# A change to a kernel

A Trainium2 kernel in Tile. Each change is traced through the code before it is run; then its result is given, and at the end why.

## The reference

~~~python
import jax, jax.numpy as jnp
from jax import lax
import numpy as np
D_MODEL = 1024
BATCH = 1
SEQ = 2048
DEPTH = 2
CHUNK = 64
MIX_WIDTH = D_MODEL
ATT_HEADS = 8
ATT_HEAD_DIM = 64
ATT_WIDTH = ATT_HEADS * ATT_HEAD_DIM
LEFT_CHUNKS = 8
BAND = (LEFT_CHUNKS + 1) * CHUNK
REL_CLIP = 256
RET_HEADS = 4
RET_HEAD_DIM = 128
RET_WIDTH = RET_HEADS * RET_HEAD_DIM
SPLIT_WIDTHS = (ATT_WIDTH, ATT_WIDTH, ATT_WIDTH, ATT_WIDTH,
                RET_WIDTH, RET_WIDTH, RET_WIDTH, RET_WIDTH)
IN_WIDTH = sum(SPLIT_WIDTHS)
EPS = 1e-6
ROPE_BASE = 10000.0
NEG_INF = -1e30
kernel_name = "hybrid_chunked_attn_retention"
def rms_norm(x, gain=None):
    xf = x.astype(jnp.float32)
    y = xf * lax.rsqrt(jnp.mean(xf * xf, axis=-1, keepdims=True) + EPS)
    if gain is not None:
        y = y * gain.astype(jnp.float32)
    return y.astype(x.dtype)
def rotary_tables(positions, dim):
    inv_freq = 1.0 / (ROPE_BASE ** jnp.linspace(0.0, 1.0, dim // 2, dtype=jnp.float32))
    ang = positions.astype(jnp.float32)[:, None] * inv_freq[None, :]
    return jnp.cos(ang), jnp.sin(ang)
def apply_rotary(t, cos, sin):
    t1, t2 = jnp.split(t, 2, axis=-1)
    c = cos[None, :, None, :]
    s = sin[None, :, None, :]
    return jnp.concatenate([t1 * c - t2 * s, t1 * s + t2 * c], axis=-1)
def chunked_rel_attention(q, k, v, rel_bias):
    b, s, h, dh = q.shape
    nc = s // CHUNK
    qc = q.astype(jnp.float32).reshape(b, nc, CHUNK, h, dh)
    pad = ((0, 0), (LEFT_CHUNKS * CHUNK, 0), (0, 0), (0, 0))
    kp = jnp.pad(k.astype(jnp.float32), pad).reshape(b, nc + LEFT_CHUNKS, CHUNK, h, dh)
    vp = jnp.pad(v.astype(jnp.float32), pad).reshape(b, nc + LEFT_CHUNKS, CHUNK, h, dh)
    kb = jnp.concatenate([kp[:, j:j + nc] for j in range(LEFT_CHUNKS + 1)], axis=2)
    vb = jnp.concatenate([vp[:, j:j + nc] for j in range(LEFT_CHUNKS + 1)], axis=2)
    scores = jnp.einsum("bnqhd,bnkhd->bnhqk", qc, kb) * (dh ** -0.5)
    q_off = jnp.arange(CHUNK)[:, None] + LEFT_CHUNKS * CHUNK
    k_off = jnp.arange(BAND)[None, :]
    dist = q_off - k_off
    bias = rel_bias.astype(jnp.float32)[:, jnp.clip(dist, -REL_CLIP, REL_CLIP) + REL_CLIP]
    key_pos = (jnp.arange(nc)[:, None] - LEFT_CHUNKS) * CHUNK + k_off
    valid = (key_pos >= 0)[None, :, None, None, :]
    scores = jnp.where(valid, scores + bias[None, None], NEG_INF)
    p = jax.nn.softmax(scores, axis=-1)
    out = jnp.einsum("bnhqk,bnkhd->bnqhd", p, vb)
    return out.reshape(b, s, h * dh)
def chunkwise_retention(q, k, v, cos, sin):
    b, s, h, dk = q.shape
    dv = v.shape[-1]
    nc = s // CHUNK
    q = apply_rotary(q.astype(jnp.float32), cos, sin)
    k = apply_rotary(k.astype(jnp.float32), cos, sin) * (dk ** -0.5)
    v = v.astype(jnp.float32)
    log_g = jnp.log1p(-jnp.exp2(-5.0 - jnp.arange(h, dtype=jnp.float32)))
    idx = jnp.arange(CHUNK, dtype=jnp.float32)
    intra_decay = jnp.exp(jnp.abs(idx[:, None] - idx[None, :])[None] * log_g[:, None, None])
    k_decay = jnp.exp((CHUNK - 1 - idx)[None, :] * log_g[:, None])
    q_decay = jnp.exp((idx + 1.0)[None, :] * log_g[:, None])
    chunk_decay = jnp.exp(CHUNK * log_g)
    qc = q.reshape(b, nc, CHUNK, h, dk)
    kc = k.reshape(b, nc, CHUNK, h, dk)
    vc = v.reshape(b, nc, CHUNK, h, dv)
    att = jnp.einsum("bnihd,bnjhd->bnhij", qc, kc) * intra_decay[None, None]
    o_intra = jnp.einsum("bnhij,bnjhe->bnihe", att, vc)
    kv = jnp.einsum("bnjhd,hj,bnjhe->bnhde", kc, k_decay, vc)
    def step(state, kv_n):
        return state * chunk_decay[None, :, None, None] + kv_n, state
    _, states = lax.scan(step, jnp.zeros((b, h, dk, dv), jnp.float32), jnp.moveaxis(kv, 1, 0))
    states = jnp.moveaxis(states, 0, 1)
    o_inter = jnp.einsum("bnihd,hi,bnhde->bnihe", qc, q_decay, states)
    o = rms_norm(o_intra + o_inter)
    return o.reshape(b, s, h * dv)
def hybrid_layer(x, norm_gain, w_in, w_out, rel_bias, cos, sin):
    b, s, _ = x.shape
    hn = rms_norm(x, norm_gain)
    proj = hn @ w_in.astype(hn.dtype)
    cuts = list(np.cumsum(SPLIT_WIDTHS)[:-1])
    aq, ak, av, ag, rq, rk, rv, rg = jnp.split(proj, cuts, axis=-1)
    ya = chunked_rel_attention(aq.reshape(b, s, ATT_HEADS, ATT_HEAD_DIM),
                               ak.reshape(b, s, ATT_HEADS, ATT_HEAD_DIM),
                               av.reshape(b, s, ATT_HEADS, ATT_HEAD_DIM), rel_bias)
    yr = chunkwise_retention(rq.reshape(b, s, RET_HEADS, RET_HEAD_DIM),
                             rk.reshape(b, s, RET_HEADS, RET_HEAD_DIM),
                             rv.reshape(b, s, RET_HEADS, RET_HEAD_DIM), cos, sin)
    y = jnp.concatenate([ya * jax.nn.silu(ag.astype(jnp.float32)),
                         yr * jax.nn.silu(rg.astype(jnp.float32))], axis=-1).astype(x.dtype)
    return x + y @ w_out.astype(x.dtype)
def setup_inputs(seed: int = 0) -> dict:
    key = jax.random.key(seed)
    kx, kg, ki, ko, kb, kf = jax.random.split(key, 6)
    x = jax.random.normal(kx, (BATCH, SEQ, D_MODEL), jnp.float32)
    positions = jnp.arange(SEQ, dtype=jnp.int32)
    norm_gain = 1.0 + 0.02 * jax.random.normal(kg, (DEPTH, D_MODEL), jnp.float32)
    w_in = jax.random.normal(ki, (DEPTH, D_MODEL, IN_WIDTH), jnp.float32) * D_MODEL ** -0.5
    w_out = jax.random.normal(ko, (DEPTH, MIX_WIDTH, D_MODEL), jnp.float32) * MIX_WIDTH ** -0.5
    rel_bias = 0.1 * jax.random.normal(kb, (DEPTH, ATT_HEADS, 2 * REL_CLIP + 1), jnp.float32)
    final_gain = 1.0 + 0.02 * jax.random.normal(kf, (D_MODEL,), jnp.float32)
    return {"x": x, "positions": positions, "norm_gain": norm_gain, "w_in": w_in,
            "w_out": w_out, "rel_bias": rel_bias, "final_gain": final_gain}
def reference(x, positions, norm_gain, w_in, w_out, rel_bias, final_gain):
    cos, sin = rotary_tables(positions, RET_HEAD_DIM)
    for layer in range(DEPTH):
        x = hybrid_layer(x, norm_gain[layer], w_in[layer], w_out[layer], rel_bias[layer], cos, sin)
    return rms_norm(x, final_gain)
_drawn_inputs = setup_inputs
def setup_inputs(seed=0):
    import zlib
    import numpy as np
    out = dict(_drawn_inputs(seed))
    spreads = {}
    factors = {'rel_bias': 8.0, 'final_gain': 2.703}
    for name, (base, spread) in spreads.items():
        noise = np.random.default_rng([zlib.crc32(name.encode()), seed]).standard_normal(out[name].shape)
        drawn = base * np.exp(spread * noise) if base else spread * noise
        out[name] = __import__('jax').numpy.asarray(drawn.astype(out[name].dtype))
    for name, factor in factors.items():
        out[name] = (out[name] * factor).astype(out[name].dtype)
    return out
~~~

## The kernel

This version passes the check below. Parts that the changes do not touch are left out, as marked.

~~~python
from contextlib import ExitStack
import concourse.bass as bass
import concourse.tile as tile
from concourse import mybir
from concourse.masks import make_identity
from concourse._compat import with_exitstack
F16 = mybir.dt.float16
BF16 = mybir.dt.bfloat16
F32 = mybir.dt.float32
I32 = mybir.dt.int32
AF = mybir.ActivationFunctionType
ALU = mybir.AluOpType
AX = mybir.AxisListType
PSUM = bass.MemoryType.PSUM
DRAM = bass.MemoryType.DRAM
P = 128
EPS = 1e-6
SQRT_HALF_PI = 1.5707963267948966
RELW = 767
NEG = -1e20
LN_PSC = 10 * 0.6931471805599453
@with_exitstack
def hybrid_trunk(ctx: ExitStack, tc: tile.TileContext, x, pos, gain, gcol, w_in, w_out, rel, fgain,
                 invf, dmask, dcol, out):
    nc = tc.nc
    SEQ, D = x.shape
    DEPTH = w_in.shape[0]
    KT = D // P
    NT = SEQ // P
    NS = SEQ // 512
    NSW = 4
    act, dve, pool, pe, sp = nc.scalar, nc.vector, nc.gpsimd, nc.tensor, nc.sync
    cp = ctx.enter_context(tc.tile_pool(name="cp", bufs=1))
    b1 = ctx.enter_context(tc.tile_pool(name="b1", bufs=1))
    b2 = ctx.enter_context(tc.tile_pool(name="b2", bufs=2))
    b3 = ctx.enter_context(tc.tile_pool(name="b3", bufs=3))
    hp = ctx.enter_context(tc.tile_pool(name="hp", bufs=NS))
    w4 = ctx.enter_context(tc.tile_pool(name="w4", bufs=5))
    gp = ctx.enter_context(tc.tile_pool(name="gp", bufs=5))
    dp = ctx.enter_context(tc.tile_pool(name="dp", bufs=1, space=DRAM))
    psD = ctx.enter_context(tc.tile_pool(name="psD", bufs=2, space=PSUM))
    psS = ctx.enter_context(tc.tile_pool(name="psS", bufs=1, space=PSUM))
    psR = ctx.enter_context(tc.tile_pool(name="psR", bufs=4, space=PSUM))
    warm = cp.tile([P, 1], F32, tag="warm", name="warm")
    pool.memset(warm, 0.0)
    act.activation(warm, warm, AF.Exp)
    ones = cp.tile([P, 1], BF16, tag="ones", name="ones")
    pool.memset(ones, 1.0)
    ident = cp.tile([P, P], F32, tag="ident", name="ident")
    make_identity(nc, ident)
    nident = cp.tile([P, P], BF16, tag="nident", name="nident")
    pool.tensor_scalar(nident, ident, -1.0, None, op0=ALU.mult)
    lnsc = cp.tile([P, 1], F32, tag="lnsc", name="lnsc")
    pool.memset(lnsc, LN_PSC)
    mhalf = cp.tile([P, 1], F32, tag="mhalf", name="mhalf")
    pool.memset(mhalf, -0.5)
    invf_sb = cp.tile([P, 1], F32, tag="invf", name="invf_sb")
    gsb = cp.tile([P, DEPTH * KT], F32, tag="gsb", name="gsb")
    msk = cp.tile([P, 4, P], F32, tag="msk", name="msk")
    dcs = cp.tile([P, 12], F32, tag="dcs", name="dcs")
    y_d = [dp.tile([P, D], F32, tag=f"y_d{t}", name=f"y_d{t}") for t in range(NT)]
    x_d = [dp.tile([P, D], F32, tag=f"x_d{t}", name=f"x_d{t}") for t in range(NT)]
    tab_d = [dp.tile([2, P, 512], F32, tag=f"tab{n}", name=f"tab{n}") for n in range(NS)]
    TWO_PI = 6.283185307179586
    P1 = TWO_PI * 4096.0
    PA, PB, PC, PD = 25600.0, 134.0, 1.921875, 84.0 / 16384.0
    PE_ = P1 - PA - PB - PC - PD
    QA = 6.28125
    QB = round((TWO_PI - QA) * 2.0 ** 21) / 2.0 ** 21
    QC = TWO_PI - QA - QB
    MAGIC = 12582912.0
    PI_CL = 3.14159250259399414
    def tables(ns, wks):
        for n, wk in zip(ns, wks):
            ang, k, r, k2 = (wk[:, i, :] for i in range(4))
            pi = k2.bitcast(I32)
            for hf in range(2):
                o = n * 512 + hf * 256
                sp.dma_start(pi[hf * 64:(hf + 1) * 64, :], pos[None, o:o + 256].to_broadcast([64, 256]))
            def mulsub(dst, kk, c):
                dve.scalar_tensor_tensor(out=dst, in0=kk, scalar=-c, in1=dst, op0=ALU.mult, op1=ALU.add)
            def rnd(dst, src, mul):
                dve.tensor_scalar(dst, src, mul, MAGIC, op0=ALU.mult, op1=ALU.add)
                dve.tensor_scalar(dst, dst, -MAGIC, None, op0=ALU.add)
            dve.tensor_copy(ang, pi)
            dve.tensor_scalar(ang, ang, invf_sb[:, 0:1], None, op0=ALU.mult)
            rnd(k, ang, 1.0 / P1)
            for c in (PA, PB, PC):
                mulsub(ang, k, c)
            yield
            dve.tensor_scalar(k2, k, -(PD + PE_), None, op0=ALU.mult)
            dve.tensor_tensor(k2, k2, ang, op=ALU.add)
            rnd(k2, k2, 1.0 / TWO_PI)
            mulsub(ang, k2, QA)
            mulsub(ang, k, PD)
            yield
            mulsub(ang, k2, QB)
            mulsub(ang, k, PE_)
            mulsub(ang, k2, QC)
            yield
            dve.tensor_scalar(ang, ang, PI_CL, -PI_CL, op0=ALU.min, op1=ALU.max)
            dve.tensor_scalar(k, ang, SQRT_HALF_PI, -TWO_PI, op0=ALU.is_gt, op1=ALU.mult)
            dve.tensor_tensor(k, k, ang, op=ALU.add)
            dve.tensor_scalar(k, k, SQRT_HALF_PI, PI_CL, op0=ALU.add, op1=ALU.min)
            yield
        for wk in wks:
            ang, k, r, k2 = (wk[:, i, :] for i in range(4))
            act.activation(r, ang, AF.Sin)
            act.activation(k2, k, AF.Sin)
            dve.tensor_scalar(ang, r, -1.0, None, op0=ALU.mult)
        yield
        for n, wk in zip(ns, wks):
            ang, k, r, k2 = (wk[:, i, :] for i in range(4))
            for hf in range(2):
                sl = slice(hf * 64, hf * 64 + 64)
                cs = slice(hf * 256, hf * 256 + 256)
                sp.dma_start(tab_d[n][0, 0:64, cs], k2[sl, :])
                sp.dma_start(tab_d[n][0, 64:128, cs], k2[sl, :])
                sp.dma_start(tab_d[n][1, 0:64, cs], ang[sl, :])
                sp.dma_start(tab_d[n][1, 64:128, cs], r[sl, :])
            yield
    class St:
        pass
    def pow2_scale(mx, lo, nm):
        e = b2.tile([P, 1], I32, tag="p2e", name=f"e{nm}")
        s = b2.tile([P, 1], I32, tag="p2s", name=f"s{nm}", bufs=8)
        i = b2.tile([P, 1], I32, tag="p2i", name=f"i{nm}", bufs=24)
        dve.tensor_scalar(mx, mx, lo, None, op0=ALU.max)
        dve.tensor_scalar(e, mx.bitcast(I32), 0x7F800000, None, op0=ALU.bitwise_and)
        dve.tensor_scalar(i, e, float(14 << 23), None, op0=ALU.subtract)
        dve.tensor_scalar(s, e, -1.0, float(268 << 23), op0=ALU.mult, op1=ALU.add)
        return s.bitcast(F32), i.bitcast(F32)
    def norm_scale(sq, nm, ig=None, k=14):
        e = b2.tile([P, 1], I32, tag="p2e", name=f"e{nm}")
        s = b2.tile([P, 1], I32, tag="p2s", name=f"s{nm}", bufs=8)
        i = b2.tile([P, 1], I32, tag="p2i", name=f"i{nm}", bufs=24)
        dve.tensor_scalar(e, sq.bitcast(I32), 24, 23, op0=ALU.logical_shift_right, op1=ALU.logical_shift_left)
        dve.tensor_scalar(s, e, -1.0, float((190 + k) << 23), op0=ALU.mult, op1=ALU.add)
        dve.tensor_scalar(i, e, float((64 - k) << 23), None, op0=ALU.add)
        if ig is not None:
            dve.tensor_tensor(i.bitcast(F32), i.bitcast(F32), ig, op=ALU.mult)
        return s.bitcast(F32), i.bitcast(F32)
    gains = {}
    def gain_load(l):
        g = gains[l]
        g.b = cp.tile([P, D], F32, tag="gb", name=f"gb{l}")
        sp.dma_start(g.b, gain[l:l + 1, :].to_broadcast([P, D]))
    def gain_scale(l):
        g = gains[l] = St()
        m = b2.tile([P, KT], F32, tag="gsq", name=f"gsq{l}")
        ss = b2.tile([P, 1], F32, tag="gss", name=f"gss{l}")
        gk = gsb[:, l * KT:(l + 1) * KT]
        dve.tensor_tensor_reduce(out=m, in0=gk, in1=gk, scale=1.0, scalar=0.0, op0=ALU.mult, op1=ALU.add, accum_out=ss)
        s_, i_ = norm_scale(allsum(lowp(ss, f"g{l}"), f"g{l}"), f"g{l}", None, -1)
        g.i = b2.tile([P, 1], F32, tag="gi", name=f"gi{l}")
        g.m = b2.tile([P, 1], F32, tag="gm", name=f"gm{l}")
        g.e = b2.tile([P, 1], F32, tag="ge", name=f"ge{l}")
        dve.tensor_copy(g.i, i_)
        dve.scalar_tensor_tensor(out=g.m, in0=g.i, scalar=2.0 ** -20 / D, in1=g.i, op0=ALU.mult, op1=ALU.mult)
        dve.scalar_tensor_tensor(out=g.e, in0=g.i, scalar=2.0 ** -20 * EPS, in1=g.i, op0=ALU.mult, op1=ALU.mult)
    def mul_cols(tag, a, b, c, nm, bufs=4):
        t_ = b2.tile([P, 1], F32, tag=tag, name=f"{tag}{nm}", bufs=bufs)
        if b is None:
            pool.tensor_scalar(t_, a, c, None, op0=ALU.mult)
        else:
            pool.tensor_scalar(t_, a, c, None, op0=ALU.mult)
            pool.tensor_tensor(t_, t_, b, op=ALU.mult)
        return t_
    hT = {}
    ring = {}
    def rms(xt, m, e, nm, junk, on_dve=False):
        ss = b2.tile([P, 1], F32, tag="ss", name=f"ss{nm}")
        if on_dve:
            dve.tensor_tensor_reduce(out=junk, in0=xt, in1=xt, scale=1.0, scalar=0.0, op0=ALU.mult, op1=ALU.add,
                                     accum_out=ss)
        else:
            act.activation(junk, xt, AF.Square, accum_out=ss)
        dve.tensor_scalar(ss, ss, m, e, op0=ALU.mult, op1=ALU.add)
        rs = b2.tile([P, 1], F32, tag="rs", name=f"rs{nm}")
        pool.tensor_tensor(rs, ss, mhalf, op=ALU.pow)
        return rs
    def norm(l, t, xt, sq_dve=False, mul_dve=False):
        n, a = divmod(t, 4)
        if a == 0:
            hT[l, n] = (hp.tile([P, KT, 512], F16, tag="hTh", name=f"hTh{l}_{n}"),
                        hp.tile([P, KT, 512], F16, tag="hTl", name=f"hTl{l}_{n}"))
        hh, hl = (h_[:, :, a * P:(a + 1) * P] for h_ in hT[l, n])
        nm = f"n{l}_{t}"
        rs = rms(xt if sq_dve else xt.rearrange("p (k c) -> p k c", c=P), gains[l].m, gains[l].e, nm,
                 psS.tile([P, D], F32, tag="S", name=f"pj{nm}") if sq_dve else hh, sq_dve)
# ... lines 191 to 193 left out
        else:
            act.activation(xt, xt, AF.Copy, scale=rs[:, 0:1])
            yield
            pool.tensor_tensor(xt, xt, gains[l].b, op=ALU.mult)
        yield
        transpose_split(xt, hh, hl, nm)
        yield
    def transpose_split(src, dh, dl, nm):
        for h in range(2):
            k0, k1 = h * KT // 2, (h + 1) * KT // 2
            pt = psR.tile([P, KT // 2, P], F32, tag="small", name=f"pt{nm}_{h}")
            for kt in range(k0, k1):
                pe.transpose(pt[:, kt - k0, :], src[:, kt * P:(kt + 1) * P], ident)
            act.activation(dh[:, k0:k1, :], pt, AF.Copy)
            dve.tensor_tensor(dl[:, k0:k1, :], pt, dh[:, k0:k1, :], op=ALU.subtract)
    TSEC = (0, 1, 4, 5)
    VSEC = (2, 6, 3, 7)
    def load_sec(src, nm, halves=False):
        v = src.rearrange("(k p) c -> p k c", p=P)
        if not halves:
            st = w4.tile([P, KT, P], F32, tag="w4", name=f"st{nm}")
            sp.dma_start(st, v)
            return [(st, 0, KT)]
        h = KT // 2
        st = [b2.tile([P, h, P], F32, tag=("rot2", "rot3")[i], name=f"st{nm}_{i}") for i in range(2)]
        for i in range(2):
            sp.dma_start(st[i], v[:, i * h:(i + 1) * h, :])
        return [(st[i], i * h, (i + 1) * h) for i in range(2)]
    def pin(ins):
        if ring.get("pin"):
            tc.keep_in_program_order(ins)
    def sumsq(sts, nm, dst):
        m1 = b2.tile([P, len(sts)], F32, tag="m1", name=f"m1{nm}", bufs=4)
        for i, (st, k0, k1) in enumerate(sts):
            pin(act.activation(st if dst is None else dst[:, k0:k1, :], st, AF.Square, accum_out=m1[:, i:i + 1]))
        if len(sts) == 2:
            dve.tensor_tensor(m1[:, 0:1], m1[:, 0:1], m1[:, 1:2], op=ALU.add)
        return m1[:, 0:1]
    def lowp(m1, nm):
        mb = b2.tile([P, 1], BF16, tag="mb", name=f"mb{nm}", bufs=4)
        dve.tensor_copy(mb, m1)
        return mb
    def allsum(mb, nm):
        ps = psR.tile([P, 512], F32, tag="small", name=f"ms{nm}")
        pe.matmul(ps[:, 0:1], ones.to_broadcast([P, P]), mb, start=True, stop=True)
        m2 = b2.tile([P, 1], F32, tag="m2", name=f"m2{nm}")
        dve.tensor_scalar(m2, ps[:, 0:1], 2.0 ** -60, None, op0=ALU.max)
        return m2
    def convert(sts, dh, dl, s_):
        for (st, k0, k1) in sts:
            pin(act.activation(dh[:, k0:k1, :], st, AF.Copy, scale=s_[:, 0:1]))
        yield
        for (st, k0, k1) in sts:
            pin(dve.scalar_tensor_tensor(out=dl[:, k0:k1, :], in0=st, scalar=s_[:, 0:1], in1=dh[:, k0:k1, :],
                                         op0=ALU.mult, op1=ALU.subtract))
        yield
    class Grp:
        tdone = 0
        vdone = 0
    class Sections:
        def __init__(self, l, s, g, halves=False):
            self.l, self.s, self.g, self.halves = l, s, g, halves
            self.nm = f"T{l}_{s}"
            self.sts, self.sq, self.iv, self.sv = [], [None] * 4, [None] * 4, [None] * 4
            g.h = b3.tile([P, 4, KT, P], F16, tag="wh", name=f"wh{self.nm}")
            g.l = b3.tile([P, 4, KT, P], F16, tag="wl", name=f"wl{self.nm}")
        def load(self, j):
            o = TSEC[j] * 512 + self.s * P
            self.sts.append(load_sec(w_in[self.l, :, o:o + P], f"{self.nm}{j}", self.halves))
        def square(self, j):
            nm = f"{self.nm}{j}"
            self.sq[j] = lowp(sumsq(self.sts[j], nm, self.g.h[:, j]), nm)
        def scale(self, j):
            nm = f"{self.nm}{j}"
            self.sv[j], self.iv[j] = norm_scale(allsum(self.sq[j], nm), nm, gains[self.l].i)
        def halves_(self, j):
            g, iv, nm = self.g, self.iv, self.nm
            yield from convert(self.sts[j], g.h[:, j], g.l[:, j], self.sv[j])
            g.tdone = j + 1
            if j == 1:
                g.c = mul_cols("c", iv[0], iv[1], 2.0 ** 9, nm)
            if j == 2:
                g.urq = mul_cols("urq", iv[2], None, 2.0 ** -10, nm)
            if j == 3:
                g.urk = mul_cols("urk", iv[3], None, 2.0 ** -10, nm)
    def prep_T(l, s, g, halves=False):
        w = Sections(l, s, g, halves)
        w.load(0)
        yield
        for j in range(4):
# ... lines 284 to 290 left out
            w.scale(j)
            yield from w.halves_(j)
    def prep_V(l, s, g):
        nm = f"V{l}_{s}"
        g.vh = b3.tile([P, KT, 512], F16, tag="wh", name=f"wh{nm}")
        g.vl = b3.tile([P, KT, 512], F16, tag="wl", name=f"wl{nm}")
        c0 = s * P
        sts = []
        def ld(j):
            o = VSEC[j] * 512 + c0
            sts.append(load_sec(w_in[l, :, o:o + P], f"{nm}{j}"))
        def cv(j, s_):
            return convert(sts[j], g.vh[:, :, j * P:(j + 1) * P], g.vl[:, :, j * P:(j + 1) * P], s_)
        ld(0)
        ld(1)
        yield
        iv = [None] * 3
        for j in range(2):
            yield
            m1 = lowp(sumsq(sts[j], f"{nm}{j}", g.vh[:, :, j * P:(j + 1) * P]), f"{nm}{j}")
            yield
            yield
            yield
            m = allsum(m1, f"{nm}{j}")
            sv, iv[j] = norm_scale(m, f"{nm}{j}", gains[l].i)
            yield from cv(j, sv)
            ld(2 + j)
        yield
        m2 = sumsq(sts[2], f"{nm}2", g.vh[:, :, 2 * P:3 * P])
        yield
        yield
        m3 = sumsq(sts[3], f"{nm}3", g.vh[:, :, 3 * P:4 * P])
        dve.tensor_tensor(m2, m2, m3, op=ALU.add)
        m2 = lowp(m2, f"{nm}2")
        yield
        yield
        yield
        m = allsum(m2, f"{nm}2")
        sv, iv[2] = norm_scale(m, f"{nm}2", gains[l].i)
        g.urv = mul_cols("urv", iv[1], None, 2.0 ** -10, nm)
        g.ugh = mul_cols("ugh", iv[2], None, 2.0 ** -11, nm)
        g.ka = mul_cols("ka", iv[0], iv[2], 2.0 ** -5, nm)
        gk = mul_cols("gqk", iv[2], dcs[:, 4 + s:5 + s], 2.0 ** -11, nm)
        dve.tensor_tensor(gk, gk, gk, op=ALU.mult)
        dve.reciprocal(gk, gk)
        g.ra = mul_cols("ra", gk, dcs[:, 8 + s:9 + s], 1.0, nm)
        g.re = mul_cols("re", gk, None, EPS, nm)
        yield from cv(2, sv)
        yield from cv(3, sv)
        g.vdone = 4
    def prep_Omax(l, go):
        nm = f"O{l}"
        mm = b2.tile([P, 1], F32, tag="omax", name=f"omax{nm}")
        st = load_sec(w_out[l, :, 0:P], f"{nm}m0")
        for j in range(KT):
# ... lines 346 to 351 left out
            else:
                dve.tensor_tensor(mm, mm, m1, op=ALU.add)
        mm = lowp(mm, nm)
        yield
        yield
        m = allsum(mm, nm)
        sv, iv = norm_scale(m, nm)
        go.os = b2.tile([P, 1], F32, tag="o_s", name=f"o_s{l}")
        go.oi = b2.tile([P, 1], F32, tag="o_i", name=f"o_i{l}")
        dve.tensor_copy(go.os, sv)
        dve.tensor_copy(go.oi, iv)
        yield
    def prep_O(l, c, g, go):
        nm = f"O{l}_{c}"
        g.vh = b3.tile([P, KT, 512], F16, tag="wh", name=f"wh{nm}")
        g.vl = b3.tile([P, KT, 512], F16, tag="wl", name=f"wl{nm}")
        sts = [load_sec(w_out[l, :, c * 512:c * 512 + P], f"{nm}0")]
        yield
        for j in range(4):
            if j < 3:
                o = c * 512 + (j + 1) * P
                sts.append(load_sec(w_out[l, :, o:o + P], f"{nm}{j + 1}"))
            yield from convert(sts[j], g.vh[:, :, j * P:(j + 1) * P], g.vl[:, :, j * P:(j + 1) * P], go.os)
    toep = {}
    def bias_scratch(l, s):
        for hh in range(2):
            h = 2 * s + hh
            d = dp.tile([P * RELW], F32, tag=f"toep{l}_{h}", name=f"toep{l}_{h}")
            sp.dma_start(d.rearrange("(p w) -> p w", w=RELW),
                         rel[l * 8 + h:l * 8 + h + 1, :].to_broadcast([P, RELW]))
            toep[l, h] = d
        yield
    def bias_tiles(l, s, g):
        g.bias = []
        for hh in range(2):
            h = 2 * s + hh
            bt = b3.tile([P, 640], F32, tag="bias", name=f"bias{l}_{h}")
            sp.dma_start(bt, toep[l, h][127:127 + P * (RELW - 1)].rearrange("(p w) -> p w", w=RELW - 1)[:, 0:640])
            pool.memset(bt[64:128, 0:64], NEG)
            pool.memset(bt[0:64, 576:640], NEG)
            g.bias.append(bt)
            yield
    pipe = []
    def flow(k):
        for p_ in list(pipe):
            if len(p_) == 3 - k:
                p_.pop(0)()
                if not p_:
                    pipe.remove(p_)
                break
    deferred = []
    def later(k, fn):
        deferred.append([k, fn])
    def tick():
        due = []
        for d in deferred:
            d[0] -= 1
            if d[0] <= 0:
                due.append(d)
        for d in due:
            deferred.remove(d)
            d[1]()
    def dense_T(l, s, n, g, st):
        hh, hl = hT[l, n]
        nm = f"{l}_{s}_{n}"
        st.tabc = b1.tile([P, 512], F32, tag="tabc", name=f"tabc{nm}")
        st.tabs = b1.tile([P, 512], F32, tag="tabs", name=f"tabs{nm}")
        def evacuate(j, ps):
            if j == 0:
                st.q = b2.tile([P, 2, 512], F16, tag="q", name=f"q{nm}")
                st.ql = b2.tile([P, 512], F16, tag="ql", name=f"ql{nm}")
                qh = b1.tile([P, 512], F16, tag="qh", name=f"qh{nm}")
                act.activation(qh, ps, AF.Copy, scale=2.0 ** -16)
                dve.scalar_tensor_tensor(out=st.ql, in0=ps, scalar=2.0 ** -16, in1=qh, op0=ALU.mult, op1=ALU.subtract)
                for hx in range(2):
                    for half in range(2):
                        sp.dma_start(st.q[half * 64:half * 64 + 64, hx, :], qh[hx * 64:hx * 64 + 64, :])
            elif j == 1:
                st.k = b3.tile([P, 2, 512], F16, tag="k", name=f"k{nm}")
                kh = b1.tile([P, 512], F16, tag="qh", name=f"kh{nm}")
                kl = b1.tile([P, 512], F16, tag="kl", name=f"kl{nm}")
                act.activation(kh, ps, AF.Copy, scale=2.0 ** -16)
                dve.scalar_tensor_tensor(out=kl, in0=ps, scalar=2.0 ** -16, in1=kh, op0=ALU.mult, op1=ALU.subtract)
                sp.dma_start(st.k[0:64, 0, :], kh[0:64, :])
                sp.dma_start(st.k[64:128, 1, :], kh[64:128, :])
                sp.dma_start(st.k[64:128, 0, :], kl[0:64, :])
                sp.dma_start(st.k[0:64, 1, :], kl[64:128, :])
            else:
                u = g.urq if j == 2 else g.urk
                raw = b1.tile([P, 512], F32, tag="raw", name=f"raw{nm}_{j}")
                swp = b1.tile([P, 512], F32, tag="swp", name=f"swp{nm}_{j}")
                rot = b2.tile([P, 512], F32, tag=f"rot{j}", name=f"rot{nm}_{j}")
                act.activation(raw, ps, AF.Copy, scale=u[:, 0:1])
                sp.dma_start(swp[0:64, :], raw[64:128, :])
                sp.dma_start(swp[64:128, :], raw[0:64, :])
                def mul(rot=rot, raw=raw, swp=swp):
                    pool.tensor_tensor(rot, raw, st.tabc, op=ALU.mult)
                    pool.tensor_tensor(swp, swp, st.tabs, op=ALU.mult)
                def add(rot=rot, swp=swp):
                    dve.tensor_tensor(rot, rot, swp, op=ALU.add)
                later(1, mul)
                later(3, add)
                if j == 2:
                    st.rq = rot
                else:
                    st.rk = rot
        first = (l, s, n) == (0, 0, 0)
        if first:
            ps = [psD.tile([P, 512], F32, tag="dense", name=f"dT{nm}_{j}") for j in range(2)]
# ... lines 461 to 465 left out
                        pe.matmul(ps[j][:, cs], w_[:, j, kt, :], h_[:, kt, cs], start=(m == 0), stop=(m == 23))
                        m += 1
                if a == 3:
                    evacuate(j, ps[j])
                yield
        for j in range(2 if first else 0, 4):
            if j == 2:
                sp.dma_start(st.tabc, tab_d[n][0])
                sp.dma_start(st.tabs, tab_d[n][1])
            ps = psD.tile([P, 512], F32, tag="dense", name=f"dT{nm}_{j}")
            while g.tdone <= j:
                pull(1)
            m = 0
            for kt in range(KT):
                for (w_, h_) in ((g.h, hh), (g.h, hl), (g.l, hh)):
# ... lines 481 to 486 left out
    def dense_V(l, s, n, g, st):
        hh, hl = hT[l, n]
        nm = f"{l}_{s}_{n}"
        st.vh = b3.tile([P, 4, 2, 65], F16, tag="vh", name=f"vh{nm}")
        st.vl = b3.tile([P, 4, 2, 65], F16, tag="vl", name=f"vl{nm}")
        pool.memset(st.vh[:, :, :, 64:65], 1.0)
        pool.memset(st.vl[:, :, :, 64:65], 0.0)
        st.rv, st.g = [], []
        while g.vdone < 4:
            pull(1)
        for a in range(4):
            ps = psD.tile([P, 512], F32, tag="dense", name=f"dV{nm}_{a}")
            m = 0
            for kt in range(KT):
                for (w_, h_) in ((g.vh, hh), (g.vl, hh), (g.vh, hl)):
                    pe.matmul(ps, h_[:, kt, a * P:(a + 1) * P], w_[:, kt, :], start=(m == 0), stop=(m == 23))
                    m += 1
                    if m in (8, 16):
                        yield
            rv = gp.tile([P, P], F32, tag="rv", name=f"rv{nm}_{a}")
            gt = gp.tile([P, 256], F32, tag="gt", name=f"gt{nm}_{a}")
            pv_ = ps[:, 0:P].rearrange("p (h d) -> p h d", h=2)
            vh_ = st.vh[:, a, :, 0:64]
            act.activation(vh_, pv_, AF.Copy, scale=2.0 ** -16)
            act.activation(gt, ps[:, 256:512], AF.Tanh, scale=g.ugh[:, 0:1])
            act.activation(rv, ps[:, P:256], AF.Copy, scale=g.urv[:, 0:1])
            dve.scalar_tensor_tensor(out=st.vl[:, a, :, 0:64], in0=pv_, scalar=2.0 ** -16, in1=vh_,
                                     op0=ALU.mult, op1=ALU.subtract)
            dve.scalar_tensor_tensor(out=gt, in0=gt, scalar=1.0, in1=ps[:, 256:512], op0=ALU.add, op1=ALU.mult)
            st.rv.append(rv)
            st.g.append(gt)
            yield
    def attention(l, s, n, g, st, prev):
# ... lines 520 to 524 left out
        def key_tile(u, b):
            tk = 4 * n + u.a - b
            return (st if tk // 4 == n else prev), tk % 4
        def qk(a, hx):
            u = St()
# ... lines 530 to 532 left out
            S = psS.tile([P, 8, P], F32, tag="S", name=f"S{u.nm}")
            cs = slice(a * P, (a + 1) * P)
            r = slice(hx * 64, hx * 64 + 64)
            for b in range(u.nb):
                q_, a_ = key_tile(u, b)
                pe.matmul(S[:, b, :], q_.k[:, hx, a_ * P:(a_ + 1) * P], st.q[:, hx, cs], start=True, stop=False)
                pe.matmul(S[:, b, :], q_.k[r, hx, a_ * P:(a_ + 1) * P], st.ql[r, cs], start=False, stop=True)
            u.t = b2.tile([P, 5, P], F32, tag="sc", name=f"sc{u.nm}")
            dve.scalar_tensor_tensor(out=u.t[:, 0:u.nb], in0=S[:, 0:u.nb], scalar=g.c[:, 0:1],
                                     in1=g.bias[hx].rearrange("p (b q) -> p b q", q=P)[:, 0:u.nb],
                                     op0=ALU.mult, op1=ALU.add)
            u.bm = b1.tile([P, P], F32, tag="bm", name=f"bm{u.nm}")
            dve.tensor_reduce(u.bm, u.t[:, 0:u.nb].rearrange("p b q -> p q b"), axis=AX.X, op=ALU.max)
            return u
        def mx(u):
            sm = psR.tile([P, 512], F32, tag="small", name=f"sm{u.nm}")
            pe.transpose(sm[:, 0:P], u.bm, ident)
            m = b2.tile([P, 1], F32, tag="mq", name=f"mq{u.nm}")
            dve.tensor_reduce(m, sm[:, 0:P], axis=AX.X, op=ALU.max)
            u.mh = b2.tile([P, 1], BF16, tag="mh", name=f"mh{u.nm}")
            u.ml = b2.tile([P, 1], BF16, tag="ml", name=f"ml{u.nm}")
            dve.tensor_copy(u.mh, m)
            dve.tensor_tensor(u.ml, m, u.mh, op=ALU.subtract)
        def rep(u):
            sm = psR.tile([P, 512], F32, tag="small", name=f"mr{u.nm}")
            pe.matmul(sm[:, 0:P], u.mh.to_broadcast([P, P]), nident, start=True, stop=False)
            pe.matmul(sm[:, 0:P], u.ml.to_broadcast([P, P]), nident, start=False, stop=True)
            v = u.t[:, 0:u.nb]
            dve.tensor_tensor(v, v, sm[:, None, 0:P].to_broadcast([P, u.nb, P]), op=ALU.add)
            act.activation(v, v, AF.Exp, bias=lnsc[:, 0:1])
            u.ph = b2.tile([P, 5, P], F16, tag="ph", name=f"ph{u.nm}")
            u.pl = b2.tile([P, 5, P], F16, tag="pl", name=f"pl{u.nm}")
            act.activation(u.ph[:, 0:u.nb], v, AF.Copy)
            pool.tensor_tensor(u.pl[:, 0:u.nb], v, u.ph[:, 0:u.nb], op=ALU.subtract)
        def pv(u):
            t = 4 * n + u.a
            o = psR.tile([P, 512], F32, tag="small", name=f"o{u.nm}")
# ... lines 570 to 575 left out
            rl = b2.tile([P, 1], F32, tag="rl", name=f"rl{u.nm}")
            dve.reciprocal(rl, o[:, 64:65])
            dve.tensor_tensor(rl, rl, g.ka, op=ALU.mult)
            if u.hx == 0:
                ya[u.a] = b2.tile([P, P], F32, tag="ya", name=f"ya{u.nm}")
# ... lines 581 to 600 left out
    def retention(l, s, n, g, st):
        for a in range(4):
# ... lines 603 to 606 left out
            r1 = psR.tile([P, 512], F32, tag="small", name=f"r1{nm}")
            pe.matmul(r1[:, 0:P], st.rk[:, cs], st.rq[:, cs], start=True, stop=True)
            dT = b1.tile([P, P], F32, tag="dT", name=f"dT{nm}")
            if not last:
                pe.transpose(r1[:, P:2 * P], st.rk[:, cs], ident)
                kt_ = b1.tile([P, P], F32, tag="ktok", name=f"ktok{nm}")
# ... lines 613 to 615 left out
            r2 = psR.tile([P, 512], F32, tag="small", name=f"r2{nm}")
# ... lines 617 to 619 left out
            if not last:
                pe.matmul(r2[:, P:2 * P], kt_, st.rv[a], start=True, stop=True)
                ns = b2.tile([P, P], F32, tag="state", name=f"state{nm}")
# ... lines 623 to 628 left out
            ss = b2.tile([P, 1], F32, tag="rss", name=f"rss{nm}")
# ... lines 630 to 632 left out
            def fin(t=t, a=a, r2=r2, ss=ss, nm=nm):
                y = b1.tile([P, P], F32, tag="yr", name=f"yr{nm}")
                dve.scalar_tensor_tensor(out=y, in0=r2[:, 0:P], scalar=ss[:, 0:1], in1=st.g[a][:, P:256],
                                         op0=ALU.mult, op1=ALU.mult)
                sp.dma_start(y_d[t][:, 512 + s * P:512 + (s + 1) * P], y)
            later(1, fin)
            yield
    def y_load(l, t):
        u = St()
        u.nm = f"y{l}_{t}"
        u.t = t
        u.y = w4.tile([P, D], F32, tag="w4", name=f"yy{u.nm}")
        sp.dma_start(u.y, y_d[t])
        return u
    def x_load(l, u):
        u.x = w4.tile([P, D], F32, tag="w4", name=f"xx{u.nm}")
        sp.dma_start(u.x, x[u.t * P:(u.t + 1) * P, :] if l == 0 else x_d[u.t])
    def y_scale(u, go):
        m = b2.tile([P, 1], F32, tag="ym", name=f"ym{u.nm}")
        dve.tensor_reduce(m, u.y, axis=AX.X, op=ALU.max, apply_absolute_value=True)
        sy, iy = pow2_scale(m, 2.0 ** -80, u.nm)
        act.activation(u.y, u.y, AF.Copy, scale=sy[:, 0:1])
        u.sc = b2.tile([P, 1], F32, tag="osc", name=f"osc{u.nm}", bufs=4)
        dve.tensor_tensor(u.sc, iy, go.oi, op=ALU.mult)
    def y_split(u):
        u.h = b1.tile([P, KT, P], F16, tag=("raw", "tabc")[u.t % 2], name=f"yh{u.nm}")
        u.lo = b1.tile([P, KT, P], F16, tag=("swp", "tabs")[u.t % 2], name=f"yl{u.nm}")
        transpose_split(u.y, u.h, u.lo, u.nm)
    def final(t, xt):
        junk = psS.tile([P, D], F32, tag="S", name=f"fj{t}")
        rs = rms(xt, 1.0 / D, EPS, f"f{t}", junk)
        yield
        dve.scalar_tensor_tensor(out=xt, in0=xt, scalar=rs[:, 0:1], in1=ring["fg"], op0=ALU.mult, op1=ALU.mult)
        sp.dma_start(out[t * P:(t + 1) * P, :], xt)
        yield
        yield
    def wout_first(l, go, us):
        us.append(y_load(l, 0))
        x_load(l, us[0])
        us.append(y_load(l, 1))
        for _ in range(3):
            yield
        y_scale(us[0], go)
        yield
        yield
        y_split(us[0])
        y_scale(us[1], go)
        yield
    def wout(l, go, gc, us):
        pnorm = None
        for t in range(NT):
            u = us[t]
            for i in range(6):
                c = i // 3
                if ring["att_done"] and i % 3 == 1:
                    flow(2)
                    flow(1)
                if i in (1, 2, 3, 5) and pnorm is not None:
                    next(pnorm, None)
                if i == 1 and t + 1 < NT:
                    x_load(l, us[t + 1])
                if i == 3 and t + 1 < NT:
                    y_split(us[t + 1])
                    if t + 2 < NT:
                        us.append(y_load(l, t + 2))
                if i == 5 and t + 2 < NT:
                    y_scale(us[t + 2], go)
                if i % 3 == 0:
                    ps = psD.tile([P, 512], F32, tag="dense", name=f"dO{l}_{t}_{c}")
                for m in range(8 * (i % 3), 8 * (i % 3) + 8):
                    kt, w = divmod(m, 3)
                    h_, w_ = ((u.h, gc[c].vh), (u.h, gc[c].vl), (u.lo, gc[c].vh))[w]
                    pe.matmul(ps, h_[:, kt, :], w_[:, kt, :], start=(m == 0), stop=(m == 23))
                if i % 3 == 2:
                    xs = u.x[:, c * 512:(c + 1) * 512]
                    dve.scalar_tensor_tensor(out=xs, in0=ps, scalar=u.sc[:, 0:1], in1=xs, op0=ALU.mult, op1=ALU.add)
                if i < 5:
                    yield
# ... lines 711 to 715 left out
            yield
        if pnorm is not None:
            for _ in pnorm:
                pass
        yield
    bg = []
    def push(gen, steps):
        bg.append([gen, steps])
    def pull(k):
        for _ in range(k):
            while bg:
                try:
                    next(bg[0][0])
                    bg[0][1] -= 1
                    break
                except StopIteration:
                    bg.pop(0)
    def drain(gen):
        for _ in gen:
            pass
    groups = {}
    def grp(l, s):
        if (l, s) not in groups:
            groups[l, s] = Grp()
        return groups[l, s]
    def run(gen, att, thirds):
        left = thirds
        for _ in gen:
            tick()
            if att[0] is not None and next(att[0], att) is att:
                att[0] = None
            ring["att_done"] = att[0] is None
            todo = sum(max(b[1], 0) for b in bg)
            if todo == 0 and bg:
                todo = 1
            if bg:
                pull(min(-(-todo // max(left, 1)), todo))
            left -= 1
    def norms_from_input(ts):
        xt = {}
        def ld(t):
            if t in ts:
                xt[t] = w4.tile([P, D], F32, tag="w4", name=f"xin{t}")
                sp.dma_start(xt[t], x[t * P:(t + 1) * P, :])
        ld(ts[0])
        yield
        for t in ts:
            ld(t + 1)
            yield
            yield from norm(0, t, xt[t], False, True)
    xa = b3.tile([P, 2, D], F32, tag="wh", name="xa")
    xb = b3.tile([P, 2, D], F32, tag="wl", name="xb")
    xs0 = [xa[:, 0, :], xa[:, 1, :], xb[:, 0, :], xb[:, 1, :]]
    states = {}
    st0 = states[0, 0, 0] = St()
    g00 = grp(0, 0)
    W = Sections(0, 0, g00)
    def x_in(t):
        sp.dma_start(xs0[t], x[t * P:(t + 1) * P, :])
    def go_on(*gens):
        for g_ in gens:
            next(g_, None)
    x_in(0)
    sp.dma_start(gsb, gcol)
    W.load(0)
    gain_scale(0)
    gain_load(0)
    x_in(1)
    W.load(1)
    x_in(2)
# ... lines 786 to 790 left out
    sp.dma_start(dcs, dcol)
    nx = [norm(0, t, xs0[t], t % 2 == 0, True) for t in range(4)]
    hv = [W.halves_(j) for j in range(4)]
    go_on(nx[0])
    W.square(0)
    go_on(nx[0])
    W.scale(0)
    go_on(hv[0], nx[0], nx[1], hv[0])
    d0 = dense_T(0, 0, 0, g00, st0)
    go_on(d0, nx[1])
    W.square(1)
    go_on(nx[2], nx[1], d0)
    W.scale(1)
    go_on(hv[1], nx[2], hv[1], hv[1], nx[3])
    t0 = tables([0], [xs0[0].rearrange("p (k c) -> p k c", c=256)])
    W.square(2)
    go_on(d0, d0, nx[2], nx[3])
    W.scale(2)
    go_on(hv[2], d0, d0, hv[2], hv[2], nx[3])
    W.square(3)
    go_on(d0, d0)
    W.scale(3)
    go_on(hv[3], hv[3], hv[3])
    go_on(t0, t0, t0, t0, t0, t0)
    for l in range(1, DEPTH):
        gain_scale(l)
    push(prep_V(0, 0, g00), 23)
    push(bias_scratch(0, 0), 1)
    push(bias_tiles(0, 0, g00), 2)
    push(tables(range(1, NS), [xt_.rearrange("p (k c) -> p k c", c=256) for xt_ in xs0[1:NS]]), 4 * (NS - 1) + 1 + NS - 1)
    att = [None]
    for l in range(DEPTH):
        gO = [Grp(), Grp()]
        go = Grp()
        for s in range(NSW):
            g = grp(l, s)
            for n in range(NS):
                first = (l, s, n) == (0, 0, 0)
                ring["pin"] = (l, s, n) >= (9, 9, 9)
                if not first:
                    st = St()
                    states[l, s, n] = st
                    dT = dense_T(l, s, n, g, st)
                else:
                    st, dT = st0, d0
                if n == 0 and not first:
                    push(bias_scratch(l, s), 1)
                    push(bias_tiles(l, s, g), 2)
                if (l, s) == (0, 0):
                    if n + 1 < NS:
                        push(norms_from_input(range(4 * n + 4, 4 * n + 8)), 21)
                if n == min(1, NS - 1):
                    if s + 1 < NSW:
                        push(prep_T(l, s + 1, grp(l, s + 1)), 25)
                    else:
                        push(prep_O(l, 0, gO[0], go), 9)
                if n == NS - 1 and s == 1 and l + 1 < DEPTH:
                    gain_load(l + 1)
                if n == min(2, NS - 1) and s == 0:
                    push(prep_Omax(l, go), 11)
                run(dT, att, 13 if n == 0 else 24)
                if n == NS - 1:
                    if s + 1 < NSW:
                        push(prep_V(l, s + 1, grp(l, s + 1)), 23)
                    else:
                        push(prep_O(l, 1, gO[1], go), 9)
                if n == NS - 1 and s == NSW - 1:
                    us = []
                    push(wout_first(l, go, us), 6)
                run(dense_V(l, s, n, g, st), att, 24 if n == NS - 1 and s < NSW - 1 else 12)
                if att[0] is not None:
                    drain(att[0])
                att = [attention(l, s, n, g, st, states.get((l, s, n - 1)))]
        pull(1000)
        if l + 1 == DEPTH:
            ring["fg"] = b3.tile([P, D], F32, tag="wh", name="fg")
# ... lines 867 to 869 left out
        if l + 1 < DEPTH:
            push(prep_T(l + 1, 0, grp(l + 1, 0), True), 21)
        run((next(wo) for _ in range(6 * NT - 30 - 6)), att, 6 * NT - 30 - 6)
        pull(1000)
        if l + 1 < DEPTH:
            pV = prep_V(l + 1, 0, grp(l + 1, 0))
            next(pV)
        run(wo, att, 6)
        if l + 1 < DEPTH:
            push(pV, 22)
def _consts():
    import numpy as np
# ... lines 882 to 893 left out
    for h in range(4):
# ... lines 895 to 898 left out
        dcol[:, 8 + h] = g[h] ** (2.0 * (p + 1.0)) / 128.0
    return invf, dmask.astype(np.float32), dcol.astype(np.float32)
def arrays_of(inputs):
    import numpy as np
# ... lines 903 to 905 left out
    dep, d = a["gain"].shape
    a["gcol"] = np.ascontiguousarray(a["gain"].reshape(dep, d // 128, 128).transpose(2, 0, 1).reshape(128, -1))
    a["w_in"] = np.ascontiguousarray(inputs["w_in"])
    a["w_out"] = np.ascontiguousarray(inputs["w_out"])
# ... lines 910 to 914 left out
def kernel(**inputs):
# ... lines 916 to 922 left out
    for name, a in arrays_of(inputs).items():
        arrays[f"in_{name}_dram"] = a
        args.append(nc.dram_tensor(f"in_{name}_dram", a.shape, _mybir.dt.from_np(a.dtype), kind="ExternalInput").ap())
    shape = arrays["in_x_dram"].shape
    args.append(nc.dram_tensor("out_0_dram", shape, _mybir.dt.from_np(_np.dtype("float32")), kind="ExternalOutput").ap())
# ... lines 928 to 932 left out
~~~

## The check

Each version is built for the chip and then run in the instruction-level simulator with its race detector on. The run must end, and the outputs must be finite and agree with the reference within bounds. A version can fail by a data race, a semaphore race, a deadlock, NaN or inf, wrong values, a read of memory that it has not written, or a refusal by the build. The simulator fills memory that was never written with NaN and refuses most reads of bytes that still belong to an earlier tile. Tile gives a tile its slot at its first write; tiles of one tag take their slots in the order in which the code first writes them, while other ready work may be reordered; a deadlock over slots is found when the kernel is built. The race detector takes semaphore waits and drains, with what follows from them, as order. Queue order serves between TensorE's matmuls and transposes, except in the row-tile case below; on another engine it does not order a compute instruction's write after an earlier compute instruction's read, whatever the distance. It also counts as data races, when nothing orders them, two engines on one PSUM bank and 32-partition quadrant, reads included; two matmuls from different row tiles of one tiling mode into one bank and quadrant; and two Pool instructions in which different Q7 cores both read or both write the same 16 partitions, the cores being counted from each operand's start partition. A wait on an engine's compute instruction covers its earlier compute instructions. Most reads of SBUF or PSUM bytes last written under another tensor's name are refused, padding included.

## Change 1, to the kernel above

~~~diff
--- before.py
+++ after.py
@@ -118,6 +118,7 @@
                 sp.dma_start(tab_d[n][0, 64:128, cs], k2[sl, :])
                 sp.dma_start(tab_d[n][1, 0:64, cs], ang[sl, :])
                 sp.dma_start(tab_d[n][1, 64:128, cs], r[sl, :])
+            tab_done.add(n)
             yield
     class St:
         pass
@@ -239,10 +240,16 @@
         m2 = b2.tile([P, 1], F32, tag="m2", name=f"m2{nm}")
         dve.tensor_scalar(m2, ps[:, 0:1], 2.0 ** -60, None, op0=ALU.max)
         return m2
-    def convert(sts, dh, dl, s_):
+    def convert(sts, dh, dl, s_, on_pool=False):
         for (st, k0, k1) in sts:
             pin(act.activation(dh[:, k0:k1, :], st, AF.Copy, scale=s_[:, 0:1]))
         yield
+        if on_pool:
+            for (st, k0, k1) in sts:
+                pool.tensor_scalar(st, st, s_[:, 0:1], None, op0=ALU.mult)
+                pool.tensor_tensor(dl[:, k0:k1, :], st, dh[:, k0:k1, :], op=ALU.subtract)
+            yield
+            return
         for (st, k0, k1) in sts:
             pin(dve.scalar_tensor_tensor(out=dl[:, k0:k1, :], in0=st, scalar=s_[:, 0:1], in1=dh[:, k0:k1, :],
                                          op0=ALU.mult, op1=ALU.subtract))
@@ -268,7 +275,7 @@
             self.sv[j], self.iv[j] = norm_scale(allsum(self.sq[j], nm), nm, gains[self.l].i)
         def halves_(self, j):
             g, iv, nm = self.g, self.iv, self.nm
-            yield from convert(self.sts[j], g.h[:, j], g.l[:, j], self.sv[j])
+            yield from convert(self.sts[j], g.h[:, j], g.l[:, j], self.sv[j], (self.l, self.s, j) in ((0, 0, 3),))
             g.tdone = j + 1
             if j == 1:
                 g.c = mul_cols("c", iv[0], iv[1], 2.0 ** 9, nm)
@@ -300,7 +307,8 @@
             o = VSEC[j] * 512 + c0
             sts.append(load_sec(w_in[l, :, o:o + P], f"{nm}{j}"))
         def cv(j, s_):
-            return convert(sts[j], g.vh[:, :, j * P:(j + 1) * P], g.vl[:, :, j * P:(j + 1) * P], s_)
+            return convert(sts[j], g.vh[:, :, j * P:(j + 1) * P], g.vl[:, :, j * P:(j + 1) * P], s_,
+                           (l, s, j) in ())
         ld(0)
         ld(1)
         yield
@@ -416,6 +424,11 @@
         nm = f"{l}_{s}_{n}"
         st.tabc = b1.tile([P, 512], F32, tag="tabc", name=f"tabc{nm}")
         st.tabs = b1.tile([P, 512], F32, tag="tabs", name=f"tabs{nm}")
+        def tab_load():
+            while n not in tab_done:
+                pull(1)
+            sp.dma_start(st.tabc, tab_d[n][0])
+            sp.dma_start(st.tabs, tab_d[n][1])
         def evacuate(j, ps):
             if j == 0:
                 st.q = b2.tile([P, 2, 512], F16, tag="q", name=f"q{nm}")
@@ -437,6 +450,8 @@
                 sp.dma_start(st.k[64:128, 0, :], kl[0:64, :])
                 sp.dma_start(st.k[0:64, 1, :], kl[64:128, :])
             else:
+                if j == 2 and first:
+                    tab_load()
                 u = g.urq if j == 2 else g.urk
                 raw = b1.tile([P, 512], F32, tag="raw", name=f"raw{nm}_{j}")
                 swp = b1.tile([P, 512], F32, tag="swp", name=f"swp{nm}_{j}")
@@ -469,9 +484,8 @@
                     evacuate(j, ps[j])
                 yield
         for j in range(2 if first else 0, 4):
-            if j == 2:
-                sp.dma_start(st.tabc, tab_d[n][0])
-                sp.dma_start(st.tabs, tab_d[n][1])
+            if j == 2 and not first:
+                tab_load()
             ps = psD.tile([P, 512], F32, tag="dense", name=f"dT{nm}_{j}")
             while g.tdone <= j:
                 pull(1)
@@ -719,6 +733,7 @@
                 pass
         yield
     bg = []
+    tab_done = set()
     def push(gen, steps):
         bg.append([gen, steps])
     def pull(k):
@@ -775,8 +790,8 @@
     def go_on(*gens):
         for g_ in gens:
             next(g_, None)
+    sp.dma_start(gsb, gcol)
     x_in(0)
-    sp.dma_start(gsb, gcol)
     W.load(0)
     gain_scale(0)
     gain_load(0)
@@ -811,13 +826,12 @@
     go_on(d0, d0)
     W.scale(3)
     go_on(hv[3], hv[3], hv[3])
-    go_on(t0, t0, t0, t0, t0, t0)
     for l in range(1, DEPTH):
         gain_scale(l)
+    push(t0, 6)
     push(prep_V(0, 0, g00), 23)
     push(bias_scratch(0, 0), 1)
     push(bias_tiles(0, 0, g00), 2)
-    push(tables(range(1, NS), [xt_.rearrange("p (k c) -> p k c", c=256) for xt_ in xs0[1:NS]]), 4 * (NS - 1) + 1 + NS - 1)
     att = [None]
     for l in range(DEPTH):
         gO = [Grp(), Grp()]
@@ -837,6 +851,8 @@
                     push(bias_scratch(l, s), 1)
                     push(bias_tiles(l, s, g), 2)
                 if (l, s) == (0, 0):
+                    if n > 0:
+                        push(tables([n], [xs0[n].rearrange("p (k c) -> p k c", c=256)]), 6)
                     if n + 1 < NS:
                         push(norms_from_input(range(4 * n + 4, 4 * n + 8)), 21)
                 if n == min(1, NS - 1):
~~~

### Trace

1. The hunks, in the diff's order.
 - `tables`: `tab_done.add(n)` after the eight or so writes of `tab_d[n]`, before the last yield.
 - `convert`: an `on_pool` branch with two Pool instructions on `st`, `dh`, `dl`. `halves_` selects it only for (0,0,3).
 - `cv` of `prep_V`: passes `(l, s, j) in ()`, always False.
 - `dense_T`: a new `tab_load` with a `pull(1)` loop and the two loads into `tabc` and `tabs` (b1). It is called from `evacuate(2)` when `first`, otherwise at the head of j = 2.
 - `tab_done = set()` beside `bg`.
 - The `gsb` DMA moves ahead of `x_in(0)`.
 - `t0` is pushed with 6 steps where six `go_on` calls stood. The push of `tables(range(1, NS), ...)` goes.
 - In the loop, `tables([n], [xs0[n]...])` is pushed for (0,0), n > 0. `xs0` lives in `xa` (tag `wh`) and `xb` (tag `wl`), 3 slots each.

2. The names. `tab_done` is assigned in the outer function before `t0` is created and before any `dense_T` body runs. `first` is assigned in `dense_T` after `evacuate` is defined, but before `evacuate` is called. `n` in `tab_load` is the parameter. No unbound name is found.

3. The count of `t0`. For one n, the yields are 4 in the first loop, 1 after the Sin pair and 1 after the DMAs: 6. `tab_done.add(0)` runs on the sixth `next`. The pushed steps, 6, agree.

4. Can `tab_load` spin for ever on an empty `bg`? In the prologue, d0 is advanced 1 + 1 + 2 + 2 + 2 = 8 times, while `bg` is empty. The schedule of the first part is partly left out. Before the change, entering j = 2 there would have emitted the read of `tab_d[0]` ahead of every write of it, because `t0` ran after those calls; that version would have read unwritten DRAM. It passed, so the eighth `next` stops before j = 2. `evacuate(2)` comes later still, inside `run`, when `bg[0]` is `t0`. For n = 1, 2, 3 the push of `tables([n])` stands before `run(dT, ...)`. For s > 0 or l = 1 all four n are in the set. Each loop ends.

5. Can `pull` re-enter a running generator? `tab_load` is called by `dense_T`, which `run` iterates; it is never a member of `bg`. The members of `bg` do not call `pull`. No re-entry.

6. The budget at n = 0. `bg` = `t0` 6, `prep_V` 23, 1, 2, norms 21 = 53. `run(dT, att, 13)`: the first yield pulls ceil(53/13) = 5, the second ceil(48/12) = 4, so `t0` is written out before `evacuate(2)` after m = 24. Then `dense_V` pulls until `vdone` is 4, and its 12 yields with `left` from 12 use up the rest. So `hT[0, 1]` exists when `dense_T(0,0,1)` starts. At n = 1: 6 + 21 + 25 = 52, again used up by the end of `dense_V(0,0,1)`. At n = 2: 6 + 21 + 11. The `hT` lookup stays safe at each n.

7. Order of table write and load. For first, the loads come after all of `t0`, and `mul` (`later(1, mul)`) reads `st.tabc` after that. For n = 1, `tab_load` pulls `tables([1])` from the head of `bg` and only then emits the DMA. The tracker sees write, then read, of the DRAM tile `tab_d[n]`, so a semaphore wait stands between them. The previous `tabc` in its single slot has its readers emitted by the deferred ticks of the earlier block, well before.

8. Scratch contents. `xs0[n]` is last touched by `norm(0, n)`, whose three advances all lie in the prologue. The first table accesses write `pi` in both halves and then `ang`; `k` and `r` are written before being read. The later push changes nothing here.

9. The slots, the serious question. `wl` first writes in code order: `xb`, `T0_0.l`, `V0_0.l`, `T0_1.l`. The fourth needs a freed slot. `prep_T(0,1)` is emitted in full at n = 1 (step 6), while `xb` is still used by `tables([2])` and `tables([3])`, emitted at n = 2 and 3. `T0_0.l` lives until `dense_T(0,0,3)` and `V0_0.l` until `dense_V(0,0,3)`. Does this close a cycle? `T0_1.l` has to wait for `tables([3])` or `dense_T(0,0,3)`, both later in code.
 - `tables([3])` needs `xb` (slot already held), `invf_sb`, `pos` and its own DRAM tile. It needs no new slot from a shared tag and reads nothing that follows from `T0_1.l`. It is ready work that may be placed ahead of the blocked write.

10. What the blocked write holds meanwhile. The four `st` tiles of `T0_1` keep 4 of the 5 `w4` slots. `xin12..15` and the `Omax` stagings pass one by one through the fifth: each is loaded, consumed and released without another `w4` tile; the loop of `prep_Omax` is partly left out, but `tables([3])` does not depend on it. Four `p2s` of 8 are held, and `p2i` has 24. `dense_T(0,0,3)` uses `hT[0, 3]` from those norms, so even that second route is open. No cycle is seen.

11. `wh`: `xa`, `T0_0.h`, `V0_0.vh`, `T0_1.h`. `xa` is last used by `t0` and `tables([1])`, and `tables([1])` is pushed before `prep_T(0,1)`. This closes in code order. `V0_1` is fifth and waits for `T0_0`, freed by `dense_T(0,0,3)`, before `prep_V(0,1)` is even pushed.

12. The Pool branch. `pool.tensor_scalar(st, st, s_[:, 0:1], ...)` takes SBUF fp32 [128, 8, 128] with a per-partition fp32 scalar, then `tensor_tensor` subtracts an fp16 `dh` into an fp16 `dl`, the same mix as `u.pl`. No PSUM operand. `st` is overwritten after ACT has read it for the square and for `dh`; the tracker orders that write and the following Pool read. All operands start at partition 0, so each core stays on its own partitions. `s_` is a power of two, so the split product matches the fused one. The Trainium skill warns that consecutive Pool instructions are no barrier between cores; here each core reads only its own 16 partitions, and Tile places the wait as well.

13. Control in `convert`: two yields and `return`, as before, so three `go_on(hv[3])` set `tdone = 4` and `urk`. The moved `gsb` DMA still precedes `gain_scale(0)`. `gain_scale(1)` ahead of `t0` shares no tile with it.

14. Weighing. The riskiest new access is the late use of `xb` by `tables([3])` while `T0_1.l` already wants its slot. It is closed because `ang, k, r, k2 = (wk[:, i, :] ...)` needs only `xb` itself, so it can run first. A smaller risk is the Pool pointer scalar. The expectation is that the version builds and gives the same values.

Verdict before the run: it passes the check (chance of passing: 77 in 100).

### Result

The version passed the check.

## Why change 1 passed

A near version produced NaN or inf:

~~~text
NonfiniteError: tab0_139 has 65536 nan elements, 100%
~~~

From that version to this one:

~~~diff
--- before.py
+++ after.py
@@ -119,4 +119,5 @@
                 sp.dma_start(tab_d[n][1, 0:64, cs], ang[sl, :])
                 sp.dma_start(tab_d[n][1, 64:128, cs], r[sl, :])
+            tab_done.add(n)
             yield
     class St:
@@ -424,4 +425,9 @@
         st.tabc = b1.tile([P, 512], F32, tag="tabc", name=f"tabc{nm}")
         st.tabs = b1.tile([P, 512], F32, tag="tabs", name=f"tabs{nm}")
+        def tab_load():
+            while n not in tab_done:
+                pull(1)
+            sp.dma_start(st.tabc, tab_d[n][0])
+            sp.dma_start(st.tabs, tab_d[n][1])
         def evacuate(j, ps):
             if j == 0:
@@ -445,4 +451,6 @@
                 sp.dma_start(st.k[0:64, 1, :], kl[64:128, :])
             else:
+                if j == 2 and first:
+                    tab_load()
                 u = g.urq if j == 2 else g.urk
                 raw = b1.tile([P, 512], F32, tag="raw", name=f"raw{nm}_{j}")
@@ -477,7 +485,6 @@
                 yield
         for j in range(2 if first else 0, 4):
-            if j == 2:
-                sp.dma_start(st.tabc, tab_d[n][0])
-                sp.dma_start(st.tabs, tab_d[n][1])
+            if j == 2 and not first:
+                tab_load()
             ps = psD.tile([P, 512], F32, tag="dense", name=f"dT{nm}_{j}")
             while g.tdone <= j:
@@ -727,4 +734,5 @@
         yield
     bg = []
+    tab_done = set()
     def push(gen, steps):
         bg.append([gen, steps])
~~~

The place most easily broken is the read of `tab_d[0]`, because `t0` is now only pushed. The prologue advances `d0` 1 + 1 + 2 + 2 + 2 = 8 times. `run` then resumes `dT` before it reaches any `pull`, so a load at the head of j = 2 comes before the first step of `t0`. The near version has that plain `if j == 2:` load. Its message fits: `tab0` is wholly NaN in 65536 = 128 × 512 elements, one of the two halves of `tab_d[0]`, likely the source of `st.tabc`.

In this version `if j == 2 and not first:` skips that early load. `tab_load` runs from `evacuate` instead, and `while n not in tab_done: pull(1)` cannot pass until `tab_done.add(n)`, which follows the eight table DMAs. The deciding rule comes from the code and the message: dependencies follow the order in which instructions are traced, so a read traced before its writer gets unwritten bytes. In the kernel before the change, one `go_on` call that advanced `t0` six times before `run` protected the same load. The late use of `xb` by `tables([3])` needs no new `wl` slot, so the waiting `T0_1` tile closes no cycle.

On a chip. No chip run of this version is shown, and a pass in the simulator leaves that open.

The trace in hindsight. The forecast was right. Step 4 decided it, with steps 6 and 7: its 8 advances recount correctly, and it said that an early j = 2 load would read unwritten DRAM, which the near run shows. The sums 53 and 52 and the first shares 5 and 4 also recount. Two details are wrong without effect on the verdict. Step 1 speaks of six `go_on` calls on `t0`, where the diff removes one call with six advances. Step 4 says that `bg[0]` is `t0` at `evacuate(2)`, but by step 6 nine pulls have gone by then, so `t0` has ended and been popped, and `prep_V` is at the head; the loop of `tab_load` finds 0 in `tab_done` already. Step 7's "`tab_load` pulls `tables([1])`" is doubtful: `run` pulls 3 and 3 after two yields, already its six steps, so the loop is likely idle there; the yields of `dense_T` are partly left out. Steps 4, 6, 8 and 10 rest in part on left-out lines of `dense_T`, `norm` and `prep_Omax`. The pass settles the slot doubt of steps 9 and 10 for the build, and the Pool scalar operand for the check only.

To carry over. When a generator that writes a DRAM tile is moved from direct calls to a background queue, find which `next` of the reading generator emits the load and whether any pull comes before it. A guard should test that the writes have been traced, as `tab_done` does.
